# A change to a kernel

A Trainium2 kernel in Tile for eight cores. Each change is traced through the code before it is run; then its result is given, and at the end why.

## The inputs

From the reference program:

~~~python
D_MODEL = 1024
BATCH = 1
SEQ = 2048
DEPTH = 1
HEAD_DIM = 64
D_MIX = D_MODEL
D_RWKV = D_MIX // 2
D_FOX = D_MIX - D_RWKV
H_RWKV = D_RWKV // HEAD_DIM
H_FOX = D_FOX // HEAD_DIM
DECAY_LORA = 64
AAA_LORA = 64
Q_BLOCK = 128
NORM_EPS = 1e-6
GN_EPS = 64e-5
RW_COLS = 3 * D_RWKV + DECAY_LORA + AAA_LORA
FOX_COLS = 3 * D_FOX + H_FOX
GATE_COLS = D_MIX
D_IN_PROJ = RW_COLS + FOX_COLS + GATE_COLS
kernel_name = "hymba_rwkv7_fox_hybrid"
_first_inputs = setup_float32
_narrow_inputs = setup_float32
~~~

The reference program's inputs, by name, type and shape, before any split over the cores:

~~~text
x: bfloat16 [1, 2048, 1024]
norm_g: bfloat16 [1, 1024]
w_in: bfloat16 [1, 1024, 4232]
rw_mu: bfloat16 [1, 1664]
rw_w_up: bfloat16 [1, 64, 512]
rw_w0: bfloat16 [1, 512]
rw_a_up: bfloat16 [1, 64, 512]
rw_a0: bfloat16 [1, 512]
rw_k_k: bfloat16 [1, 512]
rw_k_a: bfloat16 [1, 512]
rw_r_k: bfloat16 [1, 8, 64]
rw_gn_g: bfloat16 [1, 512]
rw_gn_b: bfloat16 [1, 512]
fox_q_g: bfloat16 [1, 64]
fox_k_g: bfloat16 [1, 64]
fox_b_f: bfloat16 [1, 8]
w_out: bfloat16 [1, 1024, 1024]
final_g: bfloat16 [1024]
~~~

## The kernel

This version passes the check below. Parts that the changes do not touch are left out, as marked.

~~~python
import math
from itertools import zip_longest
import numpy as np
import ml_dtypes
import concourse.bass as bass
import concourse.tile as tile
from concourse import mybir
F32 = mybir.dt.float32
BF = mybir.dt.bfloat16
ACT = mybir.ActivationFunctionType
ALU = mybir.AluOpType
AX = mybir.AxisListType
GROUPS = [list(range(8))]
NEG = -1.0e30
def input_shard_spec():
    every = ("core_a", "core_b", "hbm")
    spec = {nm: (None, every) for nm in ("rw_w0", "rw_a0", "rw_k_k", "rw_k_a", "rw_gn_g", "rw_gn_b")}
    spec["rw_r_k"] = (None, every, None)
    spec["rw_w_up"] = (None, None, every)
    spec["rw_a_up"] = (None, None, every)
    return spec
def _constants():
# ... lines 23 to 38 left out
    def level(row, col, l):
        return ((row >> (l + 1)) == (col >> (l + 1))) & (((row >> l) & 1) == 1) & (((col >> l) & 1) == 0)
# ... lines 41 to 43 left out
    where, at, parts = {}, 0, []
# ... lines 45 to 49 left out
def kernel(tc, ins, outs):
# ... lines 51 to 56 left out
    ctab = nc.inline_tensor(const_np.astype(ml_dtypes.bfloat16), name="ctab")
# ... lines 58 to 62 left out
    ftab = nc.inline_tensor(ftab_np, name="ftab")
    WARM = 12
# ... lines 65 to 68 left out
    with ExitStack() as es:
        cp = es.enter_context(tc.sbuf_pool(name="cp", bufs=1))
        wk = es.enter_context(tc.sbuf_pool(name="wk", bufs=2))
# ... lines 72 to 77 left out
        def T2(name):
            return mp_.tile([128, 1024], BF, name=name)
        early = tc.sbuf_pool(name="early", bufs=1)
        ep_ = early.__enter__()
        def PA(shape=(128, 512), dt=F32):
            return pa.tile(list(shape), dt, name="pa_t", tag="pa")
        def SC(shape=(128, 512), dt=F32):
            return psc.tile(list(shape), dt, name="ps_t", tag="ps")
        pid = nc.partition_id()
        idn = cp.tile([128, 128], BF, name="idn")
        consts = cp.tile([128, ncol - 128], BF, name="consts")
        def C(k):
            a, n = where[k]
            return idn[:] if k == "ident" else consts[:, a - 128:a - 128 + n]
        xa = ep_.tile([128, 2, 1024], BF, name="xa")
        xe = ep_.tile([4, 1024], BF, name="xe")
        def load_x(eng, j, q):
            eng.dma_start(out=xa[q * 64:q * 64 + 64, j, :], in_=x[0, bass.ds(pid * 64 + (j * 2 + q) * 512, 64), :])
        def load_xe(eng, b):
            eng.dma_start(out=xe[b:b + 1, :], in_=x[0, bass.ds(pid * 64 + (b * 512 - 1) if b else (pid * 64 + 511) & 511, 1), :])
        ngr = cp.tile([8, 128], BF, name="ngr")
        rows = cp.tile([12, 64], BF, name="rows")
        wl = ep_.tile([128, 8, 136], BF, name="wl")
        wv = w_in[0].rearrange("(k p) c -> p k c", p=128)
        wt = cp.tile([128, 8, 512], BF, name="wt")
        xm = cp.tile([4, 1], F32, name="xm")
        bfv = cp.tile([8, 1], BF, name="bfv")
        nc.scalar.preload_act_table_set("exp_and_others")
        nc.scalar.dma_start(out=idn[:], in_=ctab[:, 0:128])
        nc.sync.dma_start(out=ngr[:], in_=ins["norm_g"][0, :].rearrange("(k p) -> k p", p=128))
        load_x(nc.sync, 0, 0)
        load_x(nc.scalar, 0, 1)
        nc.sync.dma_start(out=wl[:, :, 0:128], in_=wv[:, :, 1536:1664])
        load_x(nc.scalar, 1, 0)
        load_x(nc.sync, 1, 1)
        nc.scalar.dma_start(out=wl[:, :, 128:136], in_=wv[:, :, 3200:3208])
        load_xe(nc.gpsimd, 0)
        load_xe(nc.gpsimd, 1)
        load_xe(nc.gpsimd, 2)
        load_xe(nc.gpsimd, 3)
        nc.sync.dma_start(out=xm[:], in_=mtab[bass.ds(pid, 1), :].rearrange("o (p c) -> (o p) c", c=1))
        nc.sync.dma_start(out=rows[3:5, :], in_=ins["rw_mu"][0, 1536:1664].rearrange("(i c) -> i c", i=2))
        nc.sync.dma_start(out=rows[0:3, :], in_=ins["rw_mu"][0, 0:1536].rearrange("(i c) -> i c", i=3)[:, bass.ds(pid * 64, 64)])
        for n, nm in enumerate(("rw_k_k", "rw_k_a", "rw_r_k", "rw_w0", "rw_a0", "fox_q_g", "fox_k_g")):
            src = ins[nm][0, :, :] if nm == "rw_r_k" else ins[nm][0:1, :]
            (nc.sync if n % 2 else nc.gpsimd).dma_start(out=rows[5 + n:6 + n, :], in_=src)
        nc.sync.dma_start(out=bfv[:], in_=ins["fox_b_f"][0, :].rearrange("(p o) -> p o", o=1))
        offs = [0, 512, 1024, 2688, 3208, 3720, 1664, 2176]
        def load_w(eng, s):
            eng.dma_start(out=wt[:, :, s * 64:s * 64 + 64], in_=wv[:, :, bass.ds(pid * 64 + offs[s], 64)])
        wup = cp.tile([128, 64], BF, name="wup")
        load_w(nc.sync, 1)
        nc.sync.dma_start(out=wup[0:64, :], in_=ins["rw_w_up"][0])
        nc.sync.dma_start(out=wup[64:128, :], in_=ins["rw_a_up"][0])
        load_w(nc.sync, 0)
        load_w(nc.sync, 2)
        ft = cp.tile([128, 144], F32, name="ft")
        gnr = cp.tile([128, 2, 64], BF, name="gnr")
        eps6 = cp.tile([128, 5], F32, name="eps6")
        for i, v in enumerate((1e-6, 64e-5, -0.5, 10.0 * math.log(2.0), 1e-30)):
            nc.vector.memset(eps6[:, i:i + 1], v)
        qa = cp.tile([128, 2048], BF, name="qa")
        ka = cp.tile([128, 2048], BF, name="ka")
        pv = PA((128, 8), BF)
        nc.tensor.transpose(pv[:], ngr[:], C("ident")[0:8, 0:8])
        ng = cp.tile([128, 8], F32, name="ng")
        nc.vector.tensor_copy(ng[:], pv[:])
        ss = cp.tile([128, 3], F32, name="ss")
        rs = cp.tile([128, 3], F32, name="rs")
        rt = cp.tile([128, 3], F32, name="rt")
        own = [ep_.tile([128, 8, 128], BF, name="own%d" % b) for b in range(2)]
        own_l = ep_.tile([128, 2, 2, 64], BF, name="own_l")
        f_own = ep_.tile([8, 2, 2, 64], F32, name="f_own")
        hp = [hpb.tile([128, 8, 8, 128], BF, name="hp%d" % b, tag="hp%d" % b) for b in range(2)]
        hl = hpb.tile([128, 8, 2, 2, 64], BF, name="hl", tag="hl")
        f_all = cp.tile([8, 256], F32, name="f_all")
        bf32 = cp.tile([8, 1], F32, name="bf32")
        vec = cp.tile([128, 9], F32, name="vec")
        omu = cp.tile([128, 4], F32, name="omu")
        V = lambda i: vec[:, i:i + 1]
        he = ep_.tile([128, 8, 4], BF, name="he")
        pes = ep_.tile([128, 4], F32, name="pes")
        def norm_rows(n, src, i):
            sq = wk.tile([128, 1024], BF, name="sq", tag="sq", bufs=1)
            nc.scalar.activation(sq[0:n], src, ACT.Square, accum_out=ss[0:n, i:i + 1])
            nc.vector.tensor_scalar(rt[0:n, i:i + 1], ss[0:n, i:i + 1], 1.0 / 1024, 1e-6, ALU.mult, ALU.add)
            nc.gpsimd.tensor_tensor(rs[0:n, i:i + 1], rt[0:n, i:i + 1], eps6[0:n, 2:3], ALU.pow)
        def own_piece(j):
            norm_rows(128, xa[:, j, :], j)
            nc.vector.tensor_scalar_mul(xa[:, j, :], xa[:, j, :], rs[:, j:j + 1])
            for k0 in (0, 4):
                pt = PA((128, 4, 128), BF)
                for k in range(4):
                    nc.tensor.transpose(pt[:, k, :], xa[:, j, (k0 + k) * 128:(k0 + k + 1) * 128], C("ident"))
                nc.vector.tensor_tensor(own[j][:, k0:k0 + 4, :], pt[:], ng[:, k0:k0 + 4].unsqueeze(2).to_broadcast([128, 4, 128]), ALU.mult)
        def own_low(j):
            pl = PA((128, 2, 64))
            for k in range(8):
                nc.tensor.matmul(pl[:], wl[:, k, 0:128], own[j][:, k, :], start=(k == 0), stop=(k == 7))
            lm = wk.tile([128, 2, 64], F32, name="lm", tag="lm")
            nc.scalar.activation(lm[:], pl[:], ACT.Copy, scale=omu[:, 3:4])
            nc.vector.scalar_tensor_tensor(lm[:, :, 1:64], pl[:, :, 0:63], V(3), lm[:, :, 1:64], ALU.mult, ALU.add)
            nc.vector.scalar_tensor_tensor(lm[:, :, 0], pes[:, 2 * j:2 * j + 2], V(3), lm[:, :, 0], ALU.mult, ALU.add)
            nc.scalar.activation(own_l[0:64, j], lm[0:64], ACT.Tanh)
            nc.vector.tensor_copy(own_l[64:128, j], lm[64:128])
        def own_f(j):
            pf = PA((8, 128))
            for k in range(8):
                nc.tensor.matmul(pf[:], wl[:, k, 128:136], own[j][:, k, :], start=(k == 0), stop=(k == 7))
            nc.vector.tensor_scalar_add(f_own[:, j], pf[:].rearrange("p (q t) -> p q t", q=2), bf32[:])
        own_piece(0)
# ... lines 189 to 212 left out
        own_f(1)
        with tc.collective(replica_groups=GROUPS, shared_outs=[h[:] for h in hp] + [hl[:], f_all[:]], sems=4) as cc:
            def send(b):
                return cc.remote_dma_broadcast_einops(
                    hp[b][:].rearrange("p r k t -> p r (k t)"), own[b][:].rearrange("p k t -> p (k t)"),
                    remote_sem=cc.sems[b], repeat="R p c -> S p R c")
            trig = send(0)
            cc.remote_dma_broadcast_einops(
                hl[:].rearrange("p r j q t -> p r (j q t)"), own_l[:].rearrange("p j q t -> p (j q t)"),
                remote_sem=cc.sems[2], repeat="R p c -> S p R c")
            inc = cc.remote_dma_broadcast_einops(f_all[:], f_own[:].rearrange("p j q t -> p (j q t)"), remote_sem=cc.sems[3], rearrange="R S c -> S R c")
            send(1)
            cc.wait_inc(cc.sems[0], 16, acquire=[hp[0][:]])
            cc.wait_inc(cc.sems[2], 16, acquire=[hl[:]])
            cc.wait_inc(cc.sems[3], inc, acquire=[f_all[:]])
            cc.wait_inc(cc.sems[1], 16, acquire=[hp[1][:]])
        nc.scalar.dma_start(out=consts[:], in_=ctab[:, 128:])
        load_w(nc.sync, 6)
        load_w(nc.scalar, 7)
        load_w(nc.sync, 3)
        nc.sync.dma_start(out=ft[:], in_=ftab[:])
        load_w(nc.scalar, 4)
        load_w(nc.sync, 5)
        nc.sync.dma_start(out=gnr[:, 0, :], in_=ins["rw_gn_g"][0, :].partition_broadcast(128))
        nc.sync.dma_start(out=gnr[:, 1, :], in_=ins["rw_gn_b"][0, :].partition_broadcast(128))
        hv = cp.tile([128, 9], F32, name="hv")
        nc.vector.tensor_scalar_mul(hv[:], vec[:], 0.5)
        oka = cp.tile([128, 1], F32, name="oka")
        nc.vector.tensor_scalar(oka[:], V(5), -0.5, 1.0, ALU.mult, ALU.add)
        gq = cp.tile([128, 1], F32, name="gq")
        nc.vector.tensor_copy(gq[64:128], pv[64:128, 11:12])
# ... lines 244 to 249 left out
        for nm in ("r", "k", "v"):
            raw[nm] = mp_.tile([128, 2, 514], BF, name="raw_" + nm)
            nc.vector.memset(raw[nm][0:64, 0, 1:2], 0.0)
            mix[nm] = cp.tile([128, 1024], BF, name="mix_" + nm)
        vfs = cp.tile([128, 1024], BF, name="vfs")
        thw = mp_.tile([128, 16, 66], F32, name="thw")
        nc.vector.memset(thw[:, :, 0:2], 0.0)
        rst = mp_.tile([128, 8, 66], BF, name="rst")
# ... lines 258 to 260 left out
        cs = mp_.tile([128, 16, 66], F32, name="cs")
        ep = mp_.tile([128, 16, 66], BF, name="ep")
        em = mp_.tile([128, 16, 64], BF, name="em")
        ar = cp.tile([128, 2, 16, 64], BF, name="ar")
        nb = cp.tile([128, 16, 64], BF, name="nb")
        kt = cp.tile([128, 16, 64], BF, name="kt")
        rp = cp.tile([128, 16, 64], BF, name="rp")
        ect = cp.tile([128, 16], F32, name="ect")
        kp = cp.tile([128, 1024], BF, name="kp")
        rh = cp.tile([128, 16, 2, 64], BF, name="rh")
        nbt = cp.tile([128, 16, 64], BF, name="nbt")
        ktt = cp.tile([128, 16, 64], BF, name="ktt")
        vt = cp.tile([128, 16, 64], BF, name="vt")
        va = cp.tile([128, 16, 65], BF, name="va")
        nc.vector.memset(va[:, :, 64:65], 2.0)
        am = cp.tile([128, 16, 4, 64], BF, name="am")
        wu = cp.tile([128, 16, 2, 64], BF, name="wu")
        rpr = cp.tile([128, 16, 64], BF, name="rpr")
        pt_ = cp.tile([128, 16, 2, 64], BF, name="pt_")
        qq = cp.tile([128, 16, 64], BF, name="qq")
        H = cp.tile([128, 32, 64], BF, name="H")
        one8 = mp_.tile([8, 4, 64], F32, name="one8")
        nc.vector.memset(one8[:], 1.0)
        nc.vector.memset(one8[:, :, 0:1], 0.0)
        cex = cp.tile([8, 8], F32, name="cex")
        nc.vector.memset(cex[:], 0.0)
        nc.gpsimd.memset(pt_[:], 0.0)
        nc.gpsimd.memset(H[:], 0.0)
        zt = cp.tile([128, 128], BF, name="zt")
        nc.vector.memset(zt[:], 0.0)
        lam = 0.5 * math.exp(-0.5)
        def proj2(s, j):
            p = PA()
            for k in range(8):
                for h in range(2):
                    nc.tensor.matmul(p[h * 64:h * 64 + 64, :], wt[:, k, s * 64:s * 64 + 64], hp[j][:, :, k, h * 64:h * 64 + 64], start=(k == 0), stop=(k == 7))
            return p
        qk = {}
        def projqk(b):
            p = SC()
            q = b % 2
            for k in range(8):
                nc.tensor.matmul(p[:], wt[:, k, 384:512], hp[b // 2][:, :, k, q * 64:q * 64 + 64], start=(k == 0), stop=(k == 7))
            s2 = wk.tile([128, 512], BF, name="s2", tag="b2")
            nc.scalar.activation(s2[:], p[:], ACT.Square)
            qk[b] = p, s2
        def qknorm(b):
            p, s2 = qk[b]
            pn = PA()
            nc.tensor.matmul(pn[:], C("ones"), s2[:], start=True, stop=True)
            ms = wk.tile([128, 512], F32, name="ms", tag="f4", bufs=4)
            nc.scalar.activation(ms[:], pn[:], ACT.Ln, scale=1.0 / 64, bias=eps6[:, 0:1])
            rn = wk.tile([128, 512], F32, name="rn", tag="f4", bufs=4)
            nc.scalar.activation(rn[:], ms[:], ACT.Exp, scale=-0.5)
            bs = slice(b * 512, (b + 1) * 512)
            nc.vector.scalar_tensor_tensor(qa[0:64, bs], p[0:64, :], gq[0:64], rn[0:64, :], ALU.mult, ALU.mult)
            nc.vector.scalar_tensor_tensor(ka[0:64, bs], p[64:128, :], gq[64:128], rn[64:128, :], ALU.mult, ALU.mult)
        def projraw(nm, s, j):
            p = proj2(s, j)
            rw_ = raw[nm]
            nc.scalar.copy(rw_[:, j, 2:514], p[:])
            ms_ = mix[nm][:, j * 512:(j + 1) * 512]
            nc.vector.tensor_scalar_mul(ms_, rw_[:, j, 2:514], omu[:, s:s + 1])
            nc.vector.tensor_copy(rw_[64:128, j, 1:2], rw_[0:64, j, 513:514])
            if j:
                nc.vector.tensor_copy(rw_[0:64, 1, 1:2], rw_[64:128, 0, 513:514])
            nc.vector.scalar_tensor_tensor(ms_, rw_[:, j, 1:513], V(s), ms_, ALU.mult, ALU.add)
        def projv(j):
            p = proj2(3, j)
            nc.scalar.copy(vfs[:, j * 512:(j + 1) * 512], p[:])
        def wa(b):
            pw = PA()
            for h in range(2):
                nc.tensor.matmul(pw[h * 64:h * 64 + 64, :], wup[0:64, :], hl[0:64, :, b, h, :], start=True, stop=True)
            thb = wk.tile([128, 512], F32, name="thb", tag="f4", bufs=4)
            nc.scalar.activation(thb[:], pw[:], ACT.Tanh, scale=0.5, bias=hv[:, 7:8])
            nc.vector.tensor_scalar_add(thw[:, b * 8:b * 8 + 8, 2:66], thb[:].rearrange("p (c t) -> p c t", t=64), 1.0)
            pw2 = PA()
            for h in range(2):
                nc.tensor.matmul(pw2[h * 64:h * 64 + 64, :], wup[64:128, :], hl[64:128, :, b, h, :], start=True, stop=True)
            nc.scalar.activation(tha[:, b * 512:(b + 1) * 512], pw2[:], ACT.Tanh, scale=0.5, bias=hv[:, 8:9])
            js = slice(b * 8, b * 8 + 8)
            nc.vector.tensor_tensor_scan(
                cs[:, js].rearrange("p c t -> p (c t)"), rst[:].rearrange("p c t -> p (c t)"), thw[:, js].rearrange("p c t -> p (c t)"), 0.0, ALU.mult, ALU.add)
        def decays(j):
            js = slice(j * 8, j * 8 + 8)
            nc.scalar.activation(ep[:, js], cs[:, js], ACT.Exp, scale=-lam)
            nc.scalar.activation(em[:, js], cs[:, js, 2:66], ACT.Exp, scale=lam)
        HT = lambda name: wk.tile([128, 512], BF, name=name, tag=name, bufs=1)
        half_ = {}
        c3 = lambda a: a.rearrange("p (c t) -> p c t", t=64)
        def kkprep(j):
            kkr = HT("kkr")
            k2 = HT("k2")
            nc.vector.tensor_scalar_mul(kkr[:], mix["k"][:, j * 512:(j + 1) * 512], V(4))
            nc.vector.tensor_mul(k2[:], kkr[:], kkr[:])
            half_[j] = kkr, k2
            kf = HT("kf")
            nc.vector.tensor_scalar(kf[:], tha[:, j * 512:(j + 1) * 512], hv[:, 5:6], oka[:], ALU.mult, ALU.add)
            nc.gpsimd.tensor_mul(kp[:, j * 512:(j + 1) * 512], mix["k"][:, j * 512:(j + 1) * 512], kf[:])
        def kknorm(j):
            kkr, k2 = half_[j]
            pn = PA()
            nc.tensor.matmul(pn[:], C("ones"), k2[:], start=True, stop=True)
            km = wk.tile([128, 512], F32, name="km", tag="f4", bufs=4)
            nc.scalar.activation(km[:], pn[:], ACT.Ln, scale=float(2 ** 20), bias=eps6[:, 4:5])
            kn = wk.tile([128, 512], F32, name="kn", tag="f4", bufs=4)
            nc.scalar.activation(kn[:], km[:], ACT.Exp, scale=-0.5, bias=eps6[:, 3:4])
            na = HT("na")
            nc.vector.tensor_scalar(na[:], tha[:, j * 512:(j + 1) * 512], -0.5, -0.5, ALU.mult, ALU.add)
            kk = HT("kk")
            nc.vector.scalar_tensor_tensor(kk[:], kn[:], 1e12, kkr[:], ALU.min, ALU.mult)
            js = slice(j * 8, j * 8 + 8)
            bs = slice(j * 512, (j + 1) * 512)
            nc.vector.tensor_mul(ar[:, 0, js], c3(kk[:]), ep[:, js, 1:65])
            nb0 = HT("nb0")
            nc.vector.tensor_mul(nb0[:], kk[:], na[:])
            nc.vector.tensor_mul(nb[:, js], c3(nb0[:]), em[:, js])
            nc.vector.tensor_mul(ar[:, 1, js], c3(mix["r"][:, bs]), ep[:, js, 2:66])
            nc.vector.tensor_mul(kt[:, js], c3(kp[:, bs]), em[:, js])
            for h in range(2):
                T0 = j * 8 + h * 4
                for par in range(2):
                    nc.gpsimd.tensor_copy(rp[par * 64:par * 64 + 64, T0:T0 + 4, :], ar[h * 64:h * 64 + 64, 1, j * 8 + par:j * 8 + 8:2, :])
                    q = 1 - par
                    nc.gpsimd.tensor_copy(ect[q * 64:q * 64 + 64, T0:T0 + 4], ep[h * 64:h * 64 + 64, j * 8 + par:j * 8 + 8:2, 65])
        half = lambda d: d.rearrange("p (h m) c -> p m h c", h=2)
        def tok(j, src, dst, eng):
            p = PA((128, 4, 128), BF)
            for m in range(4):
                nc.tensor.transpose(p[:, m, :], src(j * 4 + m), C("ident"))
            eng(half(dst[:, j * 8:j * 8 + 8]), p[:].rearrange("p m (h c) -> p m h c", h=2))
        flat = lambda a: (lambda m: a[:, 2 * m:2 * m + 2, :].rearrange("p c t -> p (c t)"))
        plain = lambda a: (lambda m: a[:, m * 128:(m + 1) * 128])
        def tok_vt(j):
            p = PA((128, 4, 128))
            for m in range(4):
                nc.tensor.matmul(p[:, m, :], plain(mix["v"])(j * 4 + m), C("center"), start=True, stop=True)
            nc.scalar.copy(half(vt[:, j * 8:j * 8 + 8]), p[:].rearrange("p m (h c) -> p m h c", h=2))
        def tok_va(j):
            tok(j, plain(vfs), va[:, :, 0:64], nc.scalar.copy)
        def tok_rh(j):
            tok(j, flat(ar[:, 0]), rh[:, :, 0, :], nc.scalar.copy)
        def tok_nb(j):
            tok(j, flat(nb), nbt[:], nc.scalar.copy)
        def tok_kt(j):
            tok(j, flat(kt), ktt[:], nc.scalar.copy)
        fa = mp_.tile([8, 256], F32, name="fa")
        dd = fa[:].rearrange("p (b t) -> p b t", b=4)
        fb = mp_.tile([8, 256], F32, name="fb")
        fc = mp_.tile([8, 4, 64], F32, name="fc")
        dp = mp_.tile([8, 3, 256], BF, name="dp")
        off = cp.tile([8, 4], F32, name="off")
        lastdma = []
        def fgate_a():
            nc.scalar.activation(fa[:], f_all[:], ACT.Abs)
            nc.scalar.activation(fa[:], fa[:], ACT.Exp, scale=-1.0)
            nc.scalar.activation(fa[:], fa[:], ACT.Ln, bias=1.0)
            nc.gpsimd.tensor_scalar_min(fb[:], f_all[:], 0.0)
            nc.gpsimd.tensor_sub(fb[:], fa[:], fb[:])
            nc.vector.tensor_tensor_scan(fc[:].rearrange("p b t -> p (b t)"), one8[:].rearrange("p b t -> p (b t)"), fb[:], 0.0, ALU.mult, ALU.add)
            nc.vector.tensor_copy(cex[:, 4:8], fc[:, :, 63])
            for b in range(3):
                nc.vector.tensor_add(cex[:, b + 1:b + 2], cex[:, b:b + 1], cex[:, 4 + b:5 + b])
        def fgate_b():
            pc = PA((8, 4))
            nc.tensor.matmul(pc[:], ft[0:8, 0:8], cex[:, 4:8], start=True, stop=False)
            nc.tensor.matmul(pc[:], ft[0:8, 8:16], cex[:, 0:4], start=False, stop=True)
            nc.vector.tensor_copy(off[:], pc[:])
            nc.gpsimd.tensor_add(dd, fc[:], off[:].unsqueeze(2).to_broadcast([8, 4, 64]))
            ddf = fa[:]
            for i in range(3):
                nc.gpsimd.tensor_copy(dp[:, i, :], ddf)
                if i < 2:
                    nc.gpsimd.tensor_sub(ddf, ddf, dp[:, i, :])
            for i in range(3):
                for b in range(4):
                    lastdma.append(nc.sync.dma_start(
                        out=ka[64 + i:65 + i, b * 512:(b + 1) * 512].rearrange("o (r t) -> o r t", t=64),
                        in_=dp[:, i, b * 64:(b + 1) * 64]))
        def chunks(T):
            j, h, m = T // 8, (T % 8) // 4, T % 4
            for par in range(2):
                yield par, j * 8 + 2 * m + par, slice(h * 64, h * 64 + 64), slice(par * 64, par * 64 + 64)
        m4 = C("m4").rearrange("p (g t) -> p g t", t=64)
        b8 = lambda k: C(k).unsqueeze(1).to_broadcast([128, 8, 64])
        def group(g):
            gs = slice(g * 8, g * 8 + 8)
            for n, T0 in enumerate(range(g * 8, g * 8 + 8, 2)):
                p = PA((128, 2, 4, 64))
                for i in range(2):
                    for par, c, hsl, psl in chunks(T0 + i):
                        nc.tensor.matmul(p[psl, i, 0:2, :], nb[hsl, c, :], ar[hsl, :, c, :], start=True, stop=True)
                        nc.tensor.matmul(p[psl, i, 2:4, :], kt[hsl, c, :], ar[hsl, :, c, :], start=True, stop=True)
                m44 = m4.unsqueeze(1).to_broadcast([128, 2, 4, 64])
                if n % 2:
                    at = wk.tile([128, 2, 4, 64], BF, name="at", tag="at")
                    nc.scalar.copy(at[:], p[:])
                    nc.vector.tensor_tensor(am[:, T0:T0 + 2], at[:], m44, ALU.mult)
                else:
                    nc.vector.tensor_tensor(am[:, T0:T0 + 2], p[:], m44, ALU.mult)
                yield
            A = wk.tile([128, 8, 64], BF, name="A", tag="tm")
            for i0 in (0, 4):
                p = PA((128, 4, 64))
                for i in range(4):
                    for par, c, hsl, psl in chunks(g * 8 + i0 + i):
                        nc.tensor.matmul(p[psl, i, :], ar[hsl, 0, c, :], nb[hsl, c, :], start=True, stop=True)
                nc.vector.tensor_tensor(A[:, i0:i0 + 4], p[:], C("l0").unsqueeze(1).to_broadcast([128, 4, 64]), ALU.mult)
            X = wk.tile([128, 8, 64], BF, name="X", tag="X", bufs=4)
            XT = wk.tile([128, 8, 64], BF, name="XT", tag="XT", bufs=4)
            nc.vector.tensor_tensor(X[:], A[:], b8("eye2"), ALU.add)
            cts = {}
            for l in range(1, 6):
                ct = wk.tile([128, 8, 64], BF, name="ct%d" % l, tag="ct%d" % l, bufs=2)
                eng = nc.vector if l < 3 else nc.gpsimd
                eng.tensor_tensor(ct[:], am[:, gs, 0, :], b8("lt%d" % l), ALU.mult)
                cts[l] = ct
                if l == 1:
                    tm = wk.tile([128, 8, 64], BF, name="tm", tag="tm")
# ... lines 481 to 484 left out
            for i in range(8):
                T = g * 8 + i
# ... lines 487 to 489 left out
            for l in range(1, 6):
# ... lines 491 to 496 left out
                Z = wk.tile([128, 8, 64], BF, name="Z", tag="Z")
# ... lines 498 to 503 left out
                if l < 5:
# ... lines 505 to 510 left out
                    Xn = wk.tile([128, 8, 64], BF, name="Xn", tag="X", bufs=4)
                    nc.scalar.copy(Xn[:], p1[:])
                    X = Xn
                XTn = wk.tile([128, 8, 64], BF, name="XTn", tag="XT", bufs=4)
                nc.vector.tensor_tensor(XTn[:], p2[:], XT[:], ALU.add)
                XT = XTn
            yield
            for i0 in range(0, 8, 4):
                p = PA((128, 4, 2, 64))
                for i in range(4):
                    T = g * 8 + i0 + i
                    for par, c, hsl, psl in chunks(T):
                        nc.tensor.matmul(p[psl, i, :, :], XT[psl, i0 + i, :], rh[psl, T, :, :], start=True, stop=True)
                nc.scalar.copy(wu[:, g * 8 + i0:g * 8 + i0 + 4], p[:])
            yield
            p = PA((128, 8, 64))
            for i in range(8):
                T = g * 8 + i
                for par, c, hsl, psl in chunks(T):
                    nc.tensor.matmul(p[psl, i, :], wu[psl, T, 0, :], nbt[psl, T, :], start=True, stop=True)
            for par in range(2):
                psl = slice(par * 64, par * 64 + 64)
                nc.vector.tensor_tensor(pt_[psl, gs, 1 - par, :], p[psl], C("eye2")[psl].unsqueeze(1).to_broadcast([64, 8, 64]), ALU.add)
            p = PA((128, 8, 64))
            for i in range(8):
                T = g * 8 + i
                for par, c, hsl, psl in chunks(T):
                    nc.tensor.matmul(p[psl, i, :], nbt[psl, T, :], wu[psl, T, 1, :], start=True, stop=False)
                    nc.tensor.matmul(p[psl, i, :], ktt[psl, T, :], vt[psl, T, :], start=False, stop=True)
            nc.scalar.copy(qq[:, gs], p[:])
            p = PA((128, 8, 64))
            for i in range(8):
                T = g * 8 + i
# ... lines 544 to 546 left out
        E_ = mybir.EngineType
        man = tc.manual_schedule(engines={E_.PE, E_.Activation, E_.DVE})
        man.__enter__()
        warm = PA()
        for i in range(WARM):
            nc.tensor.matmul(warm[:], C("ident"), own[1][:, 0:4, :], start=True, stop=True)
        G0, G1_ = group(0), group(1)
        projraw("k", 1, 0)
        wa(0)
        decays(0)
        nc.scalar.preload_act_table_set("exp_and_others")
        kkprep(0)
        projraw("r", 0, 0)
        wa(1)
        nc.scalar.preload_act_table_set("natural_log_exp_and_others")
        kknorm(0)
        projraw("v", 2, 0)
        decays(1)
        next(G0)
        next(G0)
        projraw("k", 1, 1)
        next(G0)
        next(G0)
        tok_vt(0)
        next(G0)
        kkprep(1)
        projraw("r", 0, 1)
        next(G0)
        tok_rh(0)
        kknorm(1)
        next(G0)
        projraw("v", 2, 1)
        next(G0)
        fgate_a()
        tok_nb(0)
        tok_kt(0)
        next(G0)
        next(G1_)
        next(G0)
        next(G1_)
        next(G0)
        next(G1_)
        projqk(0)
        next(G0)
        next(G1_)
        tok_vt(1)
        next(G0)
        next(G1_)
        fgate_b()
        next(G0)
        next(G1_)
        projv(0)
        next(G0)
        next(G1_)
        qknorm(0)
        tok_va(0)
        next(G0)
        next(G1_)
        projqk(1)
        next(G0, None)
        next(G1_)
        tok_rh(1)
        tok_nb(1)
        next(G1_)
        next(G0, None)
        qknorm(1)
        man.__exit__(None, None, None)
        early.__exit__(None, None, None)
        mid.__exit__(None, None, None)
        lp = es.enter_context(tc.sbuf_pool(name="late", bufs=1, reuse_waits="tile"))
        yt = lp.tile([128, 16, 128], BF, name="yt")
        sgt = lp.tile([128, 16, 128], BF, name="sgt")
        G1 = lp.tile([128, 16, 64], BF, name="G1")
        B1 = lp.tile([128, 16, 64], BF, name="B1")
        bon = lp.tile([128, 16], F32, name="bon")
        rkp = lp.tile([128, 1024], BF, name="rkp")
        vb = lp.tile([128, 16, 64], BF, name="vb")
        gp = [lp.tile([128, 4, 128], BF, name="gp%d" % i) for i in range(2)]
        for g_ in gp:
            nc.gpsimd.memset(g_[:], 0.0)
            nc.gpsimd.memset(g_[:, :, 0:3], 1.0)
        man = tc.manual_schedule(engines={mybir.EngineType.PE})
        man.__enter__()
        def chain():
            for cg in range(31):
                T, par = cg // 2, cg % 2
                q = 1 - par
                qsl = slice(q * 64, q * 64 + 64)
                p = PA((128, 64))
                nc.tensor.matmul(p[:], C("swap"), qq[:, T, :], start=True, stop=(cg == 0))
                if cg:
                    nc.tensor.matmul(p[:], pt_[:, T, :, :], H[:, cg, :], start=False, stop=True)
                nc.scalar.activation(H[qsl, cg + 1, :], p[qsl, :], ACT.Copy, scale=ect[qsl, T:T + 1])
                yield
        def bonus():
            nc.gpsimd.tensor_mul(rkp[:], mix["r"][:], kp[:])
            nc.gpsimd.tensor_scalar(rkp[:], rkp[:], V(6), None, ALU.mult)
            p = SC((128, 8, 128), BF)
            for m in range(8):
                nc.tensor.transpose(p[:, m, :], mix["v"][:, m * 128:(m + 1) * 128], C("ident"))
            for j in range(2):
                nc.scalar.copy(half(vb[:, j * 8:j * 8 + 8]), p[:, j * 4:j * 4 + 4].rearrange("p m (h c) -> p m h c", h=2))
            pb = SC((128, 8, 2))
            for m in range(8):
                nc.tensor.matmul(pb[:, m, :], rkp[:, m * 128:(m + 1) * 128], C("ones")[:, 0:128:64], start=True, stop=True)
            nc.vector.tensor_scalar_mul(
                bon[:].rearrange("p (j h m) -> p j m h", j=2, h=2), pb[:].rearrange("p (j m) h -> p j m h", j=2), 0.5)
        nc.vector.tensor_scalar_mul(gnr[:], gnr[:], 0.5)
        def gates(b):
            p = PA((128, 4, 128))
            q, j = b % 2, b // 2
            for i in range(4):
                if i:
                    yield
                for k in range(8):
                    for e in range(2):
                        nc.tensor.matmul(p[e * 64:e * 64 + 64, i, :], hp[j][:, 2 * i + e, k, q * 64:q * 64 + 64], wt[:, k, 256:384], start=(k == 0), stop=(k == 7))
            th = wk.tile([128, 4, 128], F32, name="th", tag="f4", bufs=4)
            nc.scalar.activation(th[:], p[:], ACT.Tanh, scale=0.5)
            bs = slice(b * 4, b * 4 + 4)
            nc.vector.scalar_tensor_tensor(sgt[:, bs, :], th[:], 1.0, p[:], ALU.add, ALU.mult)
            nc.gpsimd.tensor_tensor(G1[:, bs], sgt[:, bs, 0:64], gnr[:, 0, :].unsqueeze(1).to_broadcast([128, 4, 64]), ALU.mult)
            t1 = wk.tile([128, 4, 64], F32, name="tb", tag="tb", bufs=1)
            nc.gpsimd.tensor_tensor(t1[:], vb[:, bs], bon[:, bs].unsqueeze(2).to_broadcast([128, 4, 64]), ALU.mult)
            nc.gpsimd.tensor_tensor(t1[:], t1[:], gnr[:, 1, :].unsqueeze(1).to_broadcast([128, 4, 64]), ALU.add)
            nc.gpsimd.tensor_tensor(B1[:, bs], t1[:], sgt[:, bs, 0:64], ALU.mult)
        def fox_max(G):
            mp = wk.tile([128, 4, 4], F32, name="mp", tag="mp")
            if G < 3:
                nc.vector.memset(mp[:], NEG)
            for i4 in range(4):
                i = G * 4 + i4
                for kb in range(G + 1):
                    n = 512 if kb < G else (i4 + 1) * 128
                    p = psc.tile([128, 512], F32, name="ps_t", tag="ps")
                    nc.tensor.matmul(p[:, :n], qa[:, i * 128:(i + 1) * 128], ka[:, kb * 512:kb * 512 + n], start=True, stop=(kb < G))
                    if kb == G:
                        nc.tensor.matmul(p[:, n - 128:n], C("ident"), C("mq"), start=False, stop=True)
                    nc.vector.reduce_max(mp[:, i4, kb:kb + 1], p[:, :n], AX.X)
                    yield
            gm = wk.tile([128, 4], F32, name="gm", tag="gm")
            nc.vector.tensor_reduce(gm[:], mp[:], AX.X, ALU.max, negate=True)
            g_ = gp[G % 2]
            for i in range(3):
                nc.vector.tensor_copy(g_[:, :, 3 + i], gm[:])
                if i < 2:
                    nc.vector.tensor_sub(gm[:], gm[:], g_[:, :, 3 + i])
            yield
            p = psc.tile([128, 512], F32, name="pg_t", tag="ps")
            for i4 in range(4):
                nc.tensor.matmul(p[:, i4 * 128:(i4 + 1) * 128], g_[:, i4, :], C("ident"), start=True, stop=True)
            nc.vector.tensor_copy(qa[64:70, G * 512:(G + 1) * 512], p[0:6, :])
        def fox_out(G):
            acc = po.tile([128, 4, 65], F32, name="po_t", tag="po")
            nj = 4 * G + 4
            nc.tensor.matmul(acc[:], zt[:], va[:, 0:4, :], start=True, stop=False)
            es_ = {}
            for j in range(nj + 1):
                if j:
                    pv_i0 = max(0, j - 1 - 4 * G)
                if j < nj:
                    i0 = max(0, j - 4 * G)
                    q0 = i0 * 128
                    p = PA() if G else SC()
                    diag = j >= 4 * G
                    nc.tensor.matmul(p[:, q0:512], ka[:, j * 128:(j + 1) * 128], qa[:, G * 512 + q0:(G + 1) * 512], start=True, stop=not diag)
                    if diag:
                        nc.tensor.matmul(p[:, q0:q0 + 128], C("ident"), C("mk"), start=False, stop=True)
                    e = wk.tile([128, 512], BF, name="e", tag="e", bufs=3)
                    nc.scalar.activation(e[:, q0:512], p[:, q0:512], ACT.Exp)
                    es_[j] = e
                if j:
                    e = es_.pop(j - 1)
                    for i4 in range(pv_i0, 4):
                        nc.tensor.matmul(acc[:, i4, :], e[:, i4 * 128:(i4 + 1) * 128], va[:, j - 1, :], start=False, stop=(j == nj and i4 == 3))
                if j < nj:
                    yield
            rl = wk.tile([128, 4, 1], F32, name="rl", tag="rl")
            nc.vector.reciprocal(rl[:], acc[:, :, 64:65])
            gs = slice(G * 4, G * 4 + 4)
            ob = lp.tile([128, 4, 64], BF, name="ob%d" % G)
            obs[G] = ob
            nc.vector.tensor_tensor(ob[:], acc[:, :, 0:64], rl[:].to_broadcast([128, 4, 64]), ALU.mult)
        obs = {}
        def fox_gate(G):
            gs = slice(G * 4, G * 4 + 4)
            nc.vector.tensor_tensor(yt[:, gs, 64:128], obs[G][:], sgt[:, gs, 64:128], ALU.mult)
        def rw_out(b):
            bs = slice(b * 4, b * 4 + 4)
            p = PA((128, 4, 64))
            for i in range(4):
                T = b * 4 + i
                for par in range(2):
                    psl = slice(par * 64, par * 64 + 64)
                    o = p[psl, i, :]
                    nc.tensor.matmul(o, am[psl, T, 3, :], vt[psl, T, :], start=True, stop=False)
                    nc.tensor.matmul(o, am[psl, T, 1, :], wu[psl, T, 1, :], start=False, stop=False)
                    nc.tensor.matmul(o, rpr[psl, T, :], H[psl, 2 * T + par, :], start=False, stop=True)
            y2 = wk.tile([128, 4, 64], F32, name="y2", tag="y2")
            nc.scalar.activation(y2[:], p[:], ACT.Square)
            vr = wk.tile([128, 4, 1], F32, name="vr", tag="vr")
            nc.vector.tensor_reduce(vr[:, :, 0], y2[:], AX.X, ALU.add)
            nc.vector.tensor_scalar(vr[:], vr[:], 1.0 / 64, 64e-5, ALU.mult, ALU.add)
            nc.gpsimd.tensor_tensor(vr[:], vr[:], eps6[:, 2:3].unsqueeze(1).to_broadcast([128, 4, 1]), ALU.pow)
            yn = wk.tile([128, 4, 64], BF, name="yn", tag="yn")
            nc.vector.tensor_tensor(yn[:], p[:], vr[:].to_broadcast([128, 4, 64]), ALU.mult)
            nc.vector.tensor_tensor(yn[:], yn[:], G1[:, bs], ALU.mult)
            nc.vector.tensor_tensor(yt[:, bs, 0:64], yn[:], B1[:, bs], ALU.add)
        wo = lp.tile([128, 8, 1024], BF, name="wo")
        xr = lp.tile([128, 4, 512], BF, name="xr")
        fg = lp.tile([128, 512], BF, name="fg")
        with tc.issue_after(lastdma[-1].ins):
            nc.sync.dma_start(out=wo[0:64], in_=ins["w_out"][0, 0:512, :].rearrange("(r p) d -> p r d", p=64))
            nc.sync.dma_start(out=wo[64:128], in_=ins["w_out"][0, 512:1024, :].rearrange("(r p) d -> p r d", p=64))
            for d in range(2):
                ds = slice(d * 64, d * 64 + 64)
                nc.sync.dma_start(out=xr[ds], in_=x[0].rearrange("(b n) c -> n b c", b=4)[bass.ds(pid * 64, 64), :, d * 512:(d + 1) * 512])
                nc.sync.dma_start(out=fg[ds, :], in_=ins["final_g"][d * 512:(d + 1) * 512].partition_broadcast(64))
        og = {}
        ya_all = hpb.tile([128, 4, 8, 64], BF, name="ya_all", tag="hl")
        yas = [ya_all[:, b] for b in range(4)]
        tcc = []
        def tailA(b):
            p = PA((128, 4, 128), BF)
            for i in range(4):
                nc.tensor.transpose(p[:, i, :], yt[:, b * 4 + i, :], C("ident"))
            yo = wk.tile([128, 8, 64], BF, name="yo", tag="yo")
            nc.vector.tensor_copy(yo[:].rearrange("p s t -> p (s t)"), p[:].rearrange("p i t -> p (i t)"))
            cc = tcc[0]
            inc = cc.remote_dma_broadcast_einops(yas[b], yo[:], remote_sem=cc.sems[b], rearrange="R p S t -> S p R t")
            cc.wait_inc(cc.sems[b], inc, acquire=[yas[b]])
        def tailB(b):
            ya = yas[b]
            p = PA()
            for r in range(8):
                for d in range(2):
                    nc.tensor.matmul(p[d * 64:d * 64 + 64, :], ya[:, r, :], wo[:, r, d * 512:(d + 1) * 512], start=(r == 0), stop=(r == 7))
            res = wk.tile([128, 512], F32, name="res", tag="f4", bufs=4)
            nc.vector.tensor_tensor(res[:], p[:], xr[:, b, :], ALU.add)
            sq = wk.tile([128, 1024], BF, name="sq", tag="sq", bufs=1)
            fs = wk.tile([128, 1], F32, name="fs", tag="fs")
            nc.scalar.activation(sq[:, 0:512], res[:], ACT.Square, accum_out=fs[:])
            tst[b] = (res, fs)
        tst = {}
        def tailC(b):
            res, fs = tst[b]
            pf = PA((128, 1))
            nc.tensor.matmul(pf[:], ft[:, 16:144], fs[:], start=True, stop=True)
            fr = wk.tile([128, 1], F32, name="fr", tag="fr")
            nc.vector.tensor_scalar(fr[:], pf[:], 1.0 / 1024, 1e-6, ALU.mult, ALU.add)
            nc.gpsimd.tensor_tensor(fr[:], fr[:], eps6[:, 2:3], ALU.pow)
            oo = wk.tile([128, 512], BF, name="oo", tag="b2")
            nc.vector.scalar_tensor_tensor(oo[:], res[:], fr[:], fg[:], ALU.mult, ALU.mult)
# ... lines 800 to 803 left out
            for d in range(2):
                (nc.sync if d else nc.scalar).dma_start(
                    out=out[0, b * 512:(b + 1) * 512, d * 512:(d + 1) * 512].rearrange("(r t) c -> t r c", r=8), in_=o[d * 64:d * 64 + 64])
        def open_tail():
            for h in range(2):
                t = hpb.tile([128, 8, 8, 128], BF, name="og%d" % h, tag="hp%d" % h)
                v = t[:].rearrange("p r k t -> p (r k t)")
                for e in range(2):
                    og[2 * h + e] = v[:, e * 4096:(e + 1) * 4096].rearrange("p (r c) -> p r c", r=8)
            cm = tc.collective(replica_groups=GROUPS, shared_outs=[ya_all[:]] + [og[b] for b in range(4)], sems=8)
            tcc.append(es.enter_context(cm))
        def run(gen):
            for _ in gen:
                pass
        def steps(gen, n):
            for _ in range(n):
                next(gen, None)
        ch, m0, o0, m1, m2, o1, g0, g1 = chain(), fox_max(0), fox_out(0), fox_max(1), fox_max(2), fox_out(1), gates(0), gates(1)
        units = [lambda: tok_kt(1), lambda: projqk(2), lambda: steps(m0, 2), lambda: projqk(3), lambda: steps(m0, 2), lambda: qknorm(2),
                 lambda: run(m0), lambda: projv(1), lambda: qknorm(3), lambda: tok_va(1), lambda: steps(o0, 2), lambda: bonus(), lambda: run(o0)]
        for u in units:
            next(G1_, None)
            steps(ch, 1)
            u()
        run(G1_)
        for i in range(4):
            steps(ch, 1)
            steps(m1, 1)
            steps(ch, 1)
            steps(g0, 1)
        run(g0)
        for i in range(4):
            steps(ch, 1)
            steps(m1, 1)
            steps(ch, 1)
            steps(g1, 1)
        run(g1)
        steps(m1, 1)
        for i in range(12):
            steps(ch, 1)
            steps(m2, 1)
            if i == 2:
                run(m1)
            if i >= 4:
                steps(o1, 1)
        steps(m2, 1)
        run(o1)
        run(ch)
        m3, o2, g2, g3 = fox_max(3), fox_out(2), gates(2), gates(3)
        for i in range(4):
            steps(m3, 1)
            steps(g2, 1)
            if i == 1:
                run(m2)
        run(g2)
        rw_out(0)
        rw_out(1)
        for i in range(4):
            steps(m3, 1)
            steps(g3, 1)
        run(g3)
        open_tail()
        fox_gate(0)
        fox_gate(1)
        steps(o2, 1)
        tailA(0)
        tailA(1)
        for i in range(8):
            steps(m3, 1)
            steps(o2, 1)
        steps(m3, 1)
        tailB(0)
        steps(o2, 2)
        run(m3)
        tailB(1)
        steps(o2, 1)
        tailC(0)
        rw_out(2)
        run(o2)
        fox_gate(2)
        rw_out(3)
        tailC(1)
        o3 = fox_out(3)
        steps(o3, 2)
        tailA(2)
        steps(o3, 9)
        tailB(2)
        steps(o3, 3)
        tailC(2)
        run(o3)
        fox_gate(3)
        tailA(3)
        tailB(3)
        tailC(3)
        man.__exit__(None, None, None)
~~~

## The check

Each version is built for the chip and then run in the instruction-level simulator with its race detector on. The run must end, and the outputs must be finite and agree with the reference within bounds. A version can fail by a data race, a semaphore race, a deadlock, NaN or inf, wrong values, a read of memory that it has not written, or a refusal by the build. The simulator fills memory that was never written with NaN and refuses most reads of bytes that still belong to an earlier tile. Tile gives a tile its slot at its first write; tiles of one tag take their slots in the order in which the code first writes them, while other ready work may be reordered; a deadlock over slots is found when the kernel is built.

## Change 1, to the kernel above

~~~diff
--- before.py
+++ after.py
@@ -131,6 +131,7 @@
         nc.sync.dma_start(out=wup[64:128, :], in_=ins["rw_a_up"][0])
         load_w(nc.sync, 0)
         load_w(nc.sync, 2)
+        nc.sync.dma_start(out=consts[:], in_=ctab[:, 128:])
         ft = cp.tile([128, 144], F32, name="ft")
         gnr = cp.tile([128, 2, 64], BF, name="gnr")
         eps6 = cp.tile([128, 5], F32, name="eps6")
@@ -170,16 +171,17 @@
                 for k in range(4):
                     nc.tensor.transpose(pt[:, k, :], xa[:, j, (k0 + k) * 128:(k0 + k + 1) * 128], C("ident"))
                 nc.vector.tensor_tensor(own[j][:, k0:k0 + 4, :], pt[:], ng[:, k0:k0 + 4].unsqueeze(2).to_broadcast([128, 4, 128]), ALU.mult)
+        low_done = []
         def own_low(j):
             pl = PA((128, 2, 64))
             for k in range(8):
                 nc.tensor.matmul(pl[:], wl[:, k, 0:128], own[j][:, k, :], start=(k == 0), stop=(k == 7))
-            lm = wk.tile([128, 2, 64], F32, name="lm", tag="lm")
+            lm = wk.tile([128, 2, 64], F32, name="lm", tag="lm", bufs=1)
             nc.scalar.activation(lm[:], pl[:], ACT.Copy, scale=omu[:, 3:4])
             nc.vector.scalar_tensor_tensor(lm[:, :, 1:64], pl[:, :, 0:63], V(3), lm[:, :, 1:64], ALU.mult, ALU.add)
             nc.vector.scalar_tensor_tensor(lm[:, :, 0], pes[:, 2 * j:2 * j + 2], V(3), lm[:, :, 0], ALU.mult, ALU.add)
             nc.scalar.activation(own_l[0:64, j], lm[0:64], ACT.Tanh)
-            nc.vector.tensor_copy(own_l[64:128, j], lm[64:128])
+            low_done.append(nc.vector.tensor_copy(own_l[64:128, j], lm[64:128]))
         def own_f(j):
             pf = PA((8, 128))
             for k in range(8):
@@ -226,15 +228,15 @@
             cc.wait_inc(cc.sems[2], 16, acquire=[hl[:]])
             cc.wait_inc(cc.sems[3], inc, acquire=[f_all[:]])
             cc.wait_inc(cc.sems[1], 16, acquire=[hp[1][:]])
-        nc.scalar.dma_start(out=consts[:], in_=ctab[:, 128:])
-        load_w(nc.sync, 6)
-        load_w(nc.scalar, 7)
-        load_w(nc.sync, 3)
-        nc.sync.dma_start(out=ft[:], in_=ftab[:])
-        load_w(nc.scalar, 4)
-        load_w(nc.sync, 5)
-        nc.sync.dma_start(out=gnr[:, 0, :], in_=ins["rw_gn_g"][0, :].partition_broadcast(128))
-        nc.sync.dma_start(out=gnr[:, 1, :], in_=ins["rw_gn_b"][0, :].partition_broadcast(128))
+        with tc.issue_after(low_done[-1].ins):
+            load_w(nc.sync, 6)
+            load_w(nc.scalar, 7)
+            nc.sync.dma_start(out=ft[:], in_=ftab[:])
+            load_w(nc.sync, 3)
+            load_w(nc.scalar, 4)
+            load_w(nc.sync, 5)
+            nc.sync.dma_start(out=gnr[:, 0, :], in_=ins["rw_gn_g"][0, :].partition_broadcast(128))
+            nc.sync.dma_start(out=gnr[:, 1, :], in_=ins["rw_gn_b"][0, :].partition_broadcast(128))
         hv = cp.tile([128, 9], F32, name="hv")
         nc.vector.tensor_scalar_mul(hv[:], vec[:], 0.5)
         oka = cp.tile([128, 1], F32, name="oka")
@@ -284,8 +286,9 @@
         nc.vector.memset(one8[:, :, 0:1], 0.0)
         cex = cp.tile([8, 8], F32, name="cex")
         nc.vector.memset(cex[:], 0.0)
-        nc.gpsimd.memset(pt_[:], 0.0)
-        nc.gpsimd.memset(H[:], 0.0)
+        with tc.issue_after(low_done[-1].ins):
+            nc.gpsimd.memset(pt_[:], 0.0)
+            nc.gpsimd.memset(H[:], 0.0)
         zt = cp.tile([128, 128], BF, name="zt")
         nc.vector.memset(zt[:], 0.0)
         lam = 0.5 * math.exp(-0.5)
@@ -454,7 +457,7 @@
                         nc.tensor.matmul(p[psl, i, 2:4, :], kt[hsl, c, :], ar[hsl, :, c, :], start=True, stop=True)
                 m44 = m4.unsqueeze(1).to_broadcast([128, 2, 4, 64])
                 if n % 2:
-                    at = wk.tile([128, 2, 4, 64], BF, name="at", tag="at")
+                    at = wk.tile([128, 2, 4, 64], BF, name="at", tag="at", bufs=1)
                     nc.scalar.copy(at[:], p[:])
                     nc.vector.tensor_tensor(am[:, T0:T0 + 2], at[:], m44, ALU.mult)
                 else:
@@ -553,63 +556,66 @@
         G0, G1_ = group(0), group(1)
         projraw("k", 1, 0)
         wa(0)
-        decays(0)
-        nc.scalar.preload_act_table_set("exp_and_others")
+        wa(1)
         kkprep(0)
         projraw("r", 0, 0)
-        wa(1)
         nc.scalar.preload_act_table_set("natural_log_exp_and_others")
+        decays(0)
         kknorm(0)
         projraw("v", 2, 0)
+        projraw("k", 1, 1)
         decays(1)
-        next(G0)
-        next(G0)
-        projraw("k", 1, 1)
-        next(G0)
-        next(G0)
+        kkprep(1)
+        next(G0)
+        next(G0)
+        projraw("r", 0, 1)
+        next(G0)
+        next(G0)
+        kknorm(1)
         tok_vt(0)
         next(G0)
-        kkprep(1)
-        projraw("r", 0, 1)
-        next(G0)
+        projqk(0)
+        next(G0)
+        next(G0)
+        next(G1_)
         tok_rh(0)
-        kknorm(1)
-        next(G0)
+        next(G0)
+        next(G1_)
+        fgate_a()
         projraw("v", 2, 1)
         next(G0)
-        fgate_a()
+        qknorm(0)
+        next(G1_)
+        next(G0)
+        next(G1_)
         tok_nb(0)
+        next(G0)
+        next(G1_)
         tok_kt(0)
         next(G0)
-        next(G1_)
-        next(G0)
-        next(G1_)
-        next(G0)
-        next(G1_)
-        projqk(0)
-        next(G0)
-        next(G1_)
         tok_vt(1)
+        projqk(1)
         next(G0)
         next(G1_)
         fgate_b()
         next(G0)
         next(G1_)
-        projv(0)
-        next(G0)
-        next(G1_)
-        qknorm(0)
-        tok_va(0)
-        next(G0)
-        next(G1_)
-        projqk(1)
+        qknorm(1)
+        next(G0)
+        next(G1_)
+        projqk(2)
+        next(G0)
+        next(G1_)
+        qknorm(2)
+        next(G0)
+        next(G1_)
+        projqk(3)
         next(G0, None)
         next(G1_)
-        tok_rh(1)
-        tok_nb(1)
-        next(G1_)
+        qknorm(3)
         next(G0, None)
-        qknorm(1)
+        next(G1_)
+        nc.scalar.preload_act_table_set("exp_and_others")
         man.__exit__(None, None, None)
         early.__exit__(None, None, None)
         mid.__exit__(None, None, None)
@@ -701,25 +707,24 @@
             nj = 4 * G + 4
             nc.tensor.matmul(acc[:], zt[:], va[:, 0:4, :], start=True, stop=False)
             es_ = {}
-            for j in range(nj + 1):
-                if j:
-                    pv_i0 = max(0, j - 1 - 4 * G)
+            LAG = 2
+            for j in range(nj + LAG):
                 if j < nj:
-                    i0 = max(0, j - 4 * G)
-                    q0 = i0 * 128
+                    q0 = max(0, j - 4 * G) * 128
                     p = PA() if G else SC()
                     diag = j >= 4 * G
                     nc.tensor.matmul(p[:, q0:512], ka[:, j * 128:(j + 1) * 128], qa[:, G * 512 + q0:(G + 1) * 512], start=True, stop=not diag)
                     if diag:
                         nc.tensor.matmul(p[:, q0:q0 + 128], C("ident"), C("mk"), start=False, stop=True)
-                    e = wk.tile([128, 512], BF, name="e", tag="e", bufs=3)
+                    e = wk.tile([128, 512], BF, name="e", tag="e", bufs=4)
                     nc.scalar.activation(e[:, q0:512], p[:, q0:512], ACT.Exp)
                     es_[j] = e
-                if j:
-                    e = es_.pop(j - 1)
-                    for i4 in range(pv_i0, 4):
-                        nc.tensor.matmul(acc[:, i4, :], e[:, i4 * 128:(i4 + 1) * 128], va[:, j - 1, :], start=False, stop=(j == nj and i4 == 3))
-                if j < nj:
+                jj = j - LAG
+                if jj >= 0:
+                    e = es_.pop(jj)
+                    for i4 in range(max(0, jj - 4 * G), 4):
+                        nc.tensor.matmul(acc[:, i4, :], e[:, i4 * 128:(i4 + 1) * 128], va[:, jj, :], start=False, stop=(jj == nj - 1 and i4 == 3))
+                if j < nj + LAG - 1:
                     yield
             rl = wk.tile([128, 4, 1], F32, name="rl", tag="rl")
             nc.vector.reciprocal(rl[:], acc[:, :, 64:65])
@@ -818,54 +823,43 @@
         def steps(gen, n):
             for _ in range(n):
                 next(gen, None)
-        ch, m0, o0, m1, m2, o1, g0, g1 = chain(), fox_max(0), fox_out(0), fox_max(1), fox_max(2), fox_out(1), gates(0), gates(1)
-        units = [lambda: tok_kt(1), lambda: projqk(2), lambda: steps(m0, 2), lambda: projqk(3), lambda: steps(m0, 2), lambda: qknorm(2),
-                 lambda: run(m0), lambda: projv(1), lambda: qknorm(3), lambda: tok_va(1), lambda: steps(o0, 2), lambda: bonus(), lambda: run(o0)]
-        for u in units:
-            next(G1_, None)
+        ch, m0, o0, m1, m2, o1 = chain(), fox_max(0), fox_out(0), fox_max(1), fox_max(2), fox_out(1)
+        gt = [gates(b) for b in range(4)]
+        units = [lambda: tok_rh(1), lambda: projv(0), lambda: bonus(), lambda: run(gt[0]), lambda: tok_nb(1), lambda: run(gt[1]), lambda: tok_kt(1),
+                 lambda: steps(m0, 2), lambda: projv(1), lambda: steps(m0, 2), lambda: tok_va(0), lambda: run(m0), lambda: tok_va(1),
+                 lambda: run(gt[2]), lambda: steps(o0, 3), lambda: run(o0), lambda: run(gt[3])]
+        for n, u in enumerate(units):
+            if n % 2 == 0 or n > 9:
+                next(G1_, None)
             steps(ch, 1)
             u()
         run(G1_)
         for i in range(4):
             steps(ch, 1)
-            steps(m1, 1)
-            steps(ch, 1)
-            steps(g0, 1)
-        run(g0)
-        for i in range(4):
-            steps(ch, 1)
-            steps(m1, 1)
-            steps(ch, 1)
-            steps(g1, 1)
-        run(g1)
-        steps(m1, 1)
-        for i in range(12):
+            steps(m1, 2)
+        steps(ch, 1)
+        steps(m2, 1)
+        run(m1)
+        for i in range(13):
             steps(ch, 1)
             steps(m2, 1)
-            if i == 2:
-                run(m1)
-            if i >= 4:
+            if i >= 2:
                 steps(o1, 1)
-        steps(m2, 1)
+        run(ch)
+        run(m2)
         run(o1)
-        run(ch)
-        m3, o2, g2, g3 = fox_max(3), fox_out(2), gates(2), gates(3)
-        for i in range(4):
-            steps(m3, 1)
-            steps(g2, 1)
-            if i == 1:
-                run(m2)
-        run(g2)
+        m3, o2 = fox_max(3), fox_out(2)
+        steps(m3, 2)
         rw_out(0)
+        steps(m3, 1)
         rw_out(1)
-        for i in range(4):
-            steps(m3, 1)
-            steps(g3, 1)
-        run(g3)
-        open_tail()
+        steps(m3, 2)
         fox_gate(0)
         fox_gate(1)
-        steps(o2, 1)
+        steps(m3, 1)
+        open_tail()
+        steps(o2, 2)
+        steps(m3, 2)
         tailA(0)
         tailA(1)
         for i in range(8):
~~~

### Trace

1. The diff, hunk by hunk.
 - The `consts` DMA moves from scalar, after the collective, to sync, after `load_w(nc.sync, 2)`.
 - `low_done` collects the DVE copy of `own_low`; `lm` goes to bufs=1.
 - The late loads of `wt` slots 3 to 7, `ft` and `gnr` go under `tc.issue_after(low_done[-1].ins)`, with `ft` ahead of slot 3.
 - The gpsimd memsets of `pt_` and `H` go under the same context.
 - `at` goes to bufs=1.
 - The manual section is reordered, all four `projqk`/`qknorm` pairs move into it, and `projv(0)`, `tok_va(0)`, `tok_rh(1)`, `tok_nb(1)` move out.
 - `fox_out` gets `LAG = 2` and tag `e` bufs=4.
 - The second section has 17 units, all gates early, new step counts, and a later `open_tail`.

2. `consts`. The tile is in `cp` with one slot, and its only writer is the moved DMA. `C("ident")` reads `idn`, so nothing needs `consts` before `C("ones")` in `kknorm`. The write now stands earlier than every reader. SBUF to HWDGE is an ordinary load, and Tile puts the semaphore on the readers. Closed.

3. `low_done[-1]` needs a call of `own_low` before the `with`. The calls lie in the left-out lines 189 to 212; `own_l` is sent by the collective, and `own_low` is its only printed writer. Is an empty list possible? Not if `own_l` is ever written. `.ins` is already taken from a `dma_start` result in `lastdma[-1].ins`. The context adds an edge only for instructions on the engine of `ins`, here DVE; the DMAs are on sync and scalar and the memsets on gpsimd. So it adds little or nothing, and all data edges stay tracked. An edge to an earlier-traced instruction cannot by itself form a cycle.

4. `lm` with one slot: `own_low(1)` first writes it by the ACT Copy, which must follow the Tanh and the DVE copy of call 0. Neither of those depends on call 1. `at` with one slot: the ACT copy at n=3 waits for the DVE multiply at n=1, which comes earlier in code order; the same holds from G0 to G1. No cycle. Bytes per partition: `at` gives back 1024, `lm` 512, `e` takes 1024; the pool shrinks.

5. Manual section, producers before consumers.
 - `wa(0)`, `wa(1)` write `cs` and `tha`; `decays(0)` follows, then `kknorm(0)`, which reads `ep`, `em` and `mix["r"]` half 0, written by `projraw("r", 0, 0)`. In order.
 - `kkprep(1)` reads `mix["k"]` half 1 from `projraw("k", 1, 1)`, just before, and `tha` from `wa(1)`. Its one-slot `kkr` and `k2` are free, because `kknorm(0)` stands earlier.
 - `kknorm(1)` follows `projraw("r", 0, 1)` and `decays(1)`.
 - Tanh in `wa` runs before the preload of the ln/exp set; Exp, Ln and Abs follow it; the exp set is preloaded again after `qknorm(3)`, ahead of the Tanh in `gates`. A preload does not change values by itself.

6. Slots of `ps`: each `projqk(b)` is followed by `qknorm(b)` before the next `projqk`, so one such tile is held at a time, as with b=0 and b=1 formerly. The `s2` tile has two slots in `b2`, one in use. The `f4` tiles of `qknorm` are consumed inside each call.

7. Generator steps. Bare `next(G0)` calls: 4 up to `kknorm(1)`, the 5th after `tok_vt(0)`, 6 and 7 after `projqk(0)`, 8, 9, 10, 11, 12 through `tok_kt(0)`, 13 and 14 around `fgate_b`, 15, 16, 17; then two with a default. The previous order had 16 bare calls and two with a default. Can the 17th raise StopIteration? The printed yields are 4 in the first loop, one after the `l` loop and one after `wu`, six in all. Sixteen bare calls passed, so at least ten lie in lines 481 to 510. Five equal trips of `l` with two each give 10, and any yield before that loop makes 17. The count cannot be settled from the printed lines; it stays a risk. For G1 the first section makes 12 calls, fewer than 16, so those are safe.

8. Group inputs. G0 needs `rh` half 0 at the step after the `l` loop, at least step 16; `tok_rh(0)` stands before step 8. `nbt`, `ktt` and `vt` half 0 are all written before step 13. For G1: step 13 at unit 0, then `tok_rh(1)`; 14 at n=2, 15 at n=4 with `tok_nb(1)` after it, 16 at n=6 with `tok_kt(1)`, 17 at n=8. `wu` needs `rh` at step 16 or later, and `qq` needs `nbt` and `ktt` at step 17 or later. `vt` half 1 came from `tok_vt(1)` in the first section. Closed.

9. Chain. Unit n runs cg=n; cg=16 at n=16 is the first to read T=8 of `qq` and `pt_`. By then G1 has had 12+5+7=24 calls. If it needed more, T=8 would be unwritten, but two yields per trip give about 18. Later cg: 17 to 20, 21, then 22 to 30 inside the 13 trips. `rw_out(0)` follows `run(ch)`.

10. Units: `projv(0)` at 1 before `tok_va(0)` at 10; `projv(1)` at 8 before `tok_va(1)` at 12; `bonus` at 2 writes `vb` and `bon` before `gt[0]` at 3. `m0` is finished at 11, so `qa[64:70, 0:512]` is set before `fox_out(0)` at 14. Each `gates` now runs whole, holding one PA tile.

11. `fox_out` with the lag. G=0, nj=4: j=0 and 1 only score; j=2 scores and uses jj=0; j=5 uses jj=3 with i4 from 3 and stop set at jj=3, i4=3. Live `e` at the write of j: j, j-1, j-2, three of four slots; o0, o1, o2, o3 never overlap. Columns read, `i4*128` from `max(0, jj-4G)`, match the Exp range from q0. G=1: 9 yields; `run(m1)` precedes. G=2: 13 yields, 2+8+2+1 steps, then `run(o2)`.

12. `mp` has two slots: m1 and m2 overlap by one step, and m3 starts after `run(m2)`. `gp[1]` of m1 is finished before m3. `open_tail` overlays `hp0` and `hp1` after all four gates, the last readers of `hp`; `hl` was last read in `wa`.

13. Weighing. Data order, slots and sizes close. The riskiest new read is `rh` half 1 by G1, closed by `tok_rh(1)` at unit 0. What remains is the 17th bare `next(G0)`, unseen, and the cross-engine `issue_after`; neither shows a fault in the printed lines. The forecast is a pass.

Verdict before the run: it passes the check (chance of passing: 73 in 100).

### Result

The version passed the check.

## Why change 1 passed

A near version read memory that it had not written, or went out of bounds:

~~~text
concourse.bass_interp.WorkerFailure: Worker process crashed during simulation: 1 (exit code 1), 2 (exit code 1), 3 (exit code 1), 4 (exit code 1), 5 (exit code 1), 6 (exit code 1), 7 (exit code 1), 8 (exit code 1)
Worker 1 raised RuntimeError: Attempt to read data for sbuf tensor mix_r_347 (id: 48) accessed memory that's uninitialized
(The other workers' errors are in this exception's `raised`, and on stderr.)
~~~

From that version to this one:

~~~diff
--- before.py
+++ after.py
@@ -569,8 +569,8 @@
         next(G0)
         next(G0)
+        projraw("r", 0, 1)
+        next(G0)
+        next(G0)
         kknorm(1)
-        next(G0)
-        next(G0)
-        projraw("r", 0, 1)
         tok_vt(0)
         next(G0)
~~~

The place that the near version breaks is the half-1 input of `kknorm(1)`. That call executes `nc.vector.tensor_mul(ar[:, 1, js], c3(mix["r"][:, bs]), ep[:, js, 2:66])` with `bs` covering columns 512 to 1023. Those columns of `mix["r"]` have one writer in the printed code, `projraw("r", 0, 1)`, through `ms_ = mix[nm][:, j * 512:(j + 1) * 512]`.

In this version `projraw("r", 0, 1)` stands after the second `next(G0)` and two steps before `kknorm(1)`, so the read follows the write and Tile orders the pair.

The near version has `kknorm(1)` first and `projraw("r", 0, 1)` two `next(G0)` later. Tile derives dependencies from the order in which the code traces accesses, so that read had no earlier write to wait for. The simulator then reported `mix_r_347` as uninitialized. The message names the tensor but not the reading instruction; the printed code does: besides `projraw` itself only `kknorm` and `bonus` read `mix["r"]`, and `bonus` runs in the second section, after the write in both versions, so the read is the multiply in `kknorm(1)`.

The rule comes from the code's order and the message. The other moved inputs of `kknorm(1)` also precede it: `decays(1)` writes `ep` and `em`, `kkprep(1)` writes `kp`.

On a chip. No chip run of this version is shown, and a pass in the simulator leaves that open.

The trace in hindsight. The forecast was right. Step 5 decided it: "`kknorm(1)` follows `projraw("r", 0, 1)` and `decays(1)`", exactly the pair the near version reverses; step 13 nevertheless named `rh` half 1 as the riskiest read.

Step 12 holds: `fox_max(1)` has eight score steps, all taken by `steps(m1, 2)` four times, then `steps(m2, 1)` comes before `run(m1)`, which is an overlap of one m2 step. Step 1 is false in one clause: "all four `projqk`/`qknorm` pairs move into it". Pairs 0 and 1 already stood in the manual section, so only pairs 2 and 3 move in.

Steps 7 and 9 rested on left-out lines of `group`: the 17th bare `next(G0)` and the 24 calls of G1 by n=16. The pass settles both, and the `issue_after` doubt of step 3 for the build.

To carry over. When calls are reordered in a Tile kernel, check for each moved call that every column range it reads, half by half, is written by a call that now stands earlier in the code. Tile orders a read only after writes traced before it.
